# A change to a kernel

A Trainium2 kernel in Tile. Each change is traced through the code before it is run; then its result is given, and at the end why.

## The inputs

From the reference program:

~~~python
D_MODEL = 1024
BATCH = 1
SEQ = 256
DEPTH = 2
N_A_LAYERS = DEPTH // 2
N_B_LAYERS = DEPTH - N_A_LAYERS
N_DENSE = (DEPTH + 1) // 2
N_MOE = DEPTH // 2
CONV_K = 31
N_HEADS = 16
HEAD_DIM = D_MODEL // N_HEADS
MOBA_BLOCK = 256
MOBA_TOPK = 3
Q_CHUNK = 32
D_FF = ((8 * D_MODEL // 3 + 255) // 256) * 256
N_EXPERTS = 8
TOP_K_EXPERTS = 2
D_FF_EXPERT = 7 * D_MODEL // 2
ALPHA = (2.0 * DEPTH) ** 0.25
BETA = (8.0 * DEPTH) ** -0.25
LN_EPS = 1e-5
NEG_INF = -1e30
ADA_INIT = 0.5
kernel_name = "yoco_conformer_moba_deepnorm_moe"
_drawn_inputs = setup_inputs
def setup_inputs(seed: int = 0) -> dict:
    key = jax.random.key(seed)
    ks = jax.random.split(key, 32)
    D = D_MODEL
    def nrm(k, shape, std):
        return jax.random.normal(k, shape, dtype=jnp.float32) * std
    return {
        "x": nrm(ks[0], (BATCH, SEQ, D), 1.0),
        "c": nrm(ks[1], (BATCH, D), 1.0),
        "ada_w": nrm(ks[2], (DEPTH, D, 6 * D), ADA_INIT * D ** -0.5),
        "ada_b": nrm(ks[3], (DEPTH, 6 * D), 0.01),
        "ln_g": 1.0 + nrm(ks[4], (DEPTH, 2, D), 0.05),
        "ln_b": nrm(ks[5], (DEPTH, 2, D), 0.01),
        "conv_in_w": nrm(ks[6], (N_A_LAYERS, D, 2 * D), D ** -0.5),
        "conv_in_b": nrm(ks[7], (N_A_LAYERS, 2 * D), 0.01),
        "conv_dw_w": nrm(ks[8], (N_A_LAYERS, CONV_K, D), CONV_K ** -0.5),
        "conv_dw_b": nrm(ks[9], (N_A_LAYERS, D), 0.01),
        "conv_norm_g": 1.0 + nrm(ks[10], (N_A_LAYERS, D), 0.05),
        "conv_norm_b": nrm(ks[11], (N_A_LAYERS, D), 0.01),
        "conv_out_w": nrm(ks[12], (N_A_LAYERS, D, D), BETA * D ** -0.5),
        "conv_out_b": nrm(ks[13], (N_A_LAYERS, D), 0.01),
        "kv_ada_w": nrm(ks[14], (D, 2 * D), ADA_INIT * D ** -0.5),
        "kv_ada_b": nrm(ks[15], (2 * D,), 0.01),
        "w_kv": nrm(ks[16], (D, 2 * D), D ** -0.5),
        "w_q": nrm(ks[17], (N_B_LAYERS, D, D), D ** -0.5),
        "w_o": nrm(ks[18], (N_B_LAYERS, D, D), BETA * D ** -0.5),
        "ffn_w13": nrm(ks[19], (N_DENSE, D, 2 * D_FF), D ** -0.5),
        "ffn_w2": nrm(ks[20], (N_DENSE, D_FF, D), BETA * D_FF ** -0.5),
        "router_w": nrm(ks[21], (N_MOE, D, N_EXPERTS), D ** -0.5),
        "router_b": nrm(ks[22], (N_MOE, N_EXPERTS), 0.01),
        "moe_w13": nrm(ks[23], (N_MOE, N_EXPERTS, D, 2 * D_FF_EXPERT), D ** -0.5),
        "moe_w2": nrm(ks[24], (N_MOE, N_EXPERTS, D_FF_EXPERT, D), BETA * D_FF_EXPERT ** -0.5),
    }
def setup_inputs(seed=0):
    import zlib
    import numpy as np
    out = dict(_drawn_inputs(seed))
    spreads = {}
    factors = {'ada_b': 3.382,
     'conv_in_b': 5.185,
     'conv_dw_b': 4.795,
     'conv_norm_g': 2.732,
     'conv_norm_b': 20.804,
     'conv_out_b': 3.24,
     'kv_ada_b': 5.922,
     'router_b': 3.058}
    for name, (base, spread) in spreads.items():
        noise = np.random.default_rng([zlib.crc32(name.encode()), seed]).standard_normal(out[name].shape)
        drawn = base * np.exp(spread * noise) if base else spread * noise
        out[name] = jnp.asarray(drawn.astype(out[name].dtype))
    for name, factor in factors.items():
        out[name] = (out[name] * factor).astype(out[name].dtype)
    return out
~~~

## The kernel

This version passes the check below. Parts that the changes do not touch are left out, as marked.

~~~python
import math
from contextlib import ExitStack
import numpy as np
import concourse.bass as bass
import concourse.tile as tile
from concourse import mybir
from concourse.masks import make_identity
from concourse._compat import with_exitstack
F32 = mybir.dt.float32
F32R = mybir.dt.float32r
I32 = mybir.dt.int32
U32 = mybir.dt.uint32
AF = mybir.ActivationFunctionType
ALU = mybir.AluOpType
AX = mybir.AxisListType
P = 128
D = 1024
KB = D // P
S = 256
NT = S // P
CK = 31
H = 16
DH = 64
FF = 2816
NE = 8
FE = 3584
CAP = 128
ALPHA = (2.0 * 2) ** 0.25
EPS = 1e-5
SLOPES = [2.0 ** (-8.0 * (h + 1) / H) for h in range(H)]
MASKED = 2.56e32
_INS = ["x", "c", "ada_w", "ada_b", "ln_g", "ln_b", "conv_in_w", "conv_in_b", "conv_dw_w", "conv_dw_b",
        "conv_norm_g", "conv_norm_b", "conv_out_w", "conv_out_b", "kv_ada_w", "kv_ada_b", "w_kv", "w_q",
        "w_o", "ffn_w13", "ffn_w2", "router_w", "router_b", "moe_w13", "moe_w2"]
PE_CONV_BLOCKS = (2, 5, 7)
@with_exitstack
def build(ctx: ExitStack, tc: tile.TileContext, a: dict, dbg: dict | None = None):
    nc = tc.nc
    cpool = ctx.enter_context(tc.tile_pool(name="cpool", bufs=1))
    wraw = ctx.enter_context(tc.tile_pool(name="wraw", bufs=6))
    wsp = ctx.enter_context(tc.tile_pool(name="wsp", bufs=3))
    act = ctx.enter_context(tc.tile_pool(name="act", bufs=1))
    tmp = ctx.enter_context(tc.tile_pool(name="tmp", bufs=2))
    small = ctx.enter_context(tc.tile_pool(name="small", bufs=2))
    psum = ctx.enter_context(tc.tile_pool(name="psum", bufs=4, space=bass.MemoryType.PSUM))
    def dump(name, ap):
        if dbg is not None and name in dbg:
            nc.sync.dma_start(dbg[name], ap)
    def mmps(name, shape=(P, 512)):
        t = psum.tile([P, 512], F32, tag="mm", name=name)
        return t
    def accps(name):
        return psum.tile([P, 512], F32, tag="acc", name=name)
    ident = cpool.tile([P, P], F32, name="ident")
    make_identity(nc, ident)
    ones = cpool.tile([P, P], F32, name="ones")
    nc.gpsimd.memset(ones[:], 1.0)
    sel = cpool.tile([P, 4, P], F32, name="sel")
    nc.gpsimd.memset(sel[:], 0.0)
    for g in range(4):
        nc.gpsimd.memset(sel[32 * g:32 * g + 1, g, :], 1.0)
    def load(src, shape, name):
        t = wraw.tile([P] + list(shape), F32, tag="raw", name=name)
        nc.sync.dma_start(t[:], src)
        return t
    def split(raw, shape, name):
        hi = wsp.tile([P] + list(shape), F32R, tag="whi", name=name + "_h")
        lo = wsp.tile([P] + list(shape), F32R, tag="wlo", name=name + "_l")
        nc.scalar.activation(hi[:], raw[:], AF.Copy)
        nc.vector.tensor_tensor(lo[:], raw[:], hi[:].bitcast(F32), op=ALU.subtract)
        return hi, lo
    def wtile(src, shape, name):
        return split(load(src, shape, name), shape, name)
    def mm3(out, l, r, start, stop):
        (lh, ll), (rh, rl) = l, r
        nc.tensor.matmul(out, lh, rh, start=start, stop=False)
        nc.tensor.matmul(out, ll, rh, start=False, stop=False)
        nc.tensor.matmul(out, lh, rl, start=False, stop=stop)
    rows = tmp.tile([112, P], F32, tag="h32", name="rows")
# ... lines 80 to 88 left out
    xtm = act.tile([P, NT, D], F32, tag="xtm", name="xtm")
    nc.scalar.dma_start(xtm[:], a["x"][0].rearrange("(t p) d -> p t d", p=P))
    dwrows = tmp.tile([124, 2, P], F32, tag="g32", name="dwrows")
    nc.gpsimd.dma_start(dwrows[:], a["conv_dw_w"][0].rearrange("j (k p) -> (j k) p", p=P)
                        .rearrange("(u r) p -> r u p", u=2))
    cols = cpool.tile([P, 112], F32, name="cols")
    ps = mmps("ps_cols")
    nc.tensor.transpose(ps[:, :112], rows[:], ident[:112, :112])
    nc.vector.tensor_copy(cols[:], ps[:, :112])
    C_IN_B, C_DW_B, C_NG, C_NB, C_LNG, C_LNB = 8, 24, 32, 40, 48, 80
    cact = cpool.tile([P, KB], F32, name="cact")
    nc.scalar.activation(cact[:], cols[:, 0:KB], AF.Silu)
    crep = cpool.tile([P, KB, 32], F32, name="crep")
    nc.vector.tensor_copy(crep[:], cact[:, :, None].to_broadcast([P, KB, 32]))
    dwT = cpool.tile([P, CK * KB], F32, name="dwT")
    ps = mmps("ps_dw")
    for u in range(2):
        nc.tensor.transpose(ps[:, u * 124:(u + 1) * 124], dwrows[:, u, :], ident[:124, :124])
    nc.vector.tensor_copy(dwT[:], ps[:, :248])
    def ada(w, b, name):
        bias = tmp.tile([P, 512], F32, tag="adab", name=name + "_b", bufs=1)
        nc.gpsimd.dma_start(bias[:], b.rearrange("(g n) -> g n", g=4)[:, None, :].to_broadcast([4, 32, 512]))
        ps = accps(name + "_ps")
        for k in range(KB):
            raw = load(w[k * P:(k + 1) * P, :], [2048], f"{name}_w{k}")
            for g in range(4):
                nc.tensor.matmul(ps[32 * g:32 * g + 32, :], crep[:, k, :], raw[:, g * 512:(g + 1) * 512],
                                 start=(k == 0), stop=(k == KB - 1))
        e = small.tile([P, 512], F32, tag="adae", name=name + "_e", bufs=2)
        nc.vector.tensor_tensor(e[:], ps[:], bias[:], op=ALU.add)
        return e
    def ada_cols(e, name):
        c = small.tile([P, 16], F32, tag="adac", name=name + "_c", bufs=6)
        ps = mmps(name + "_tr")
        for m in range(4):
            nc.tensor.transpose(ps[:, m * P:(m + 1) * P], e[:, m * P:(m + 1) * P], ident[:])
        nc.vector.tensor_copy(c[:].rearrange("p (g m) -> p g m", g=4),
                              ps[:].rearrange("p (m g r) -> p g m r", m=4, g=4)[:, :, :, 0])
        return c
    def gate_row(e, half, name):
        r = act.tile([P, D], F32, tag="grow", name=name, bufs=1)
        for n in range(2):
            ps = mmps(f"{name}_ps{n}")
            nc.tensor.matmul(ps[:], sel[:, 2 * half + n, :], e[:], start=True, stop=True)
            nc.scalar.activation(r[:, n * 512:(n + 1) * 512], ps[:], AF.Copy, bias=1.0)
        return r
    def row_bcast(src, name, tag="row", bufs=1):
        r = act.tile([P, D], F32, tag=tag, name=name, bufs=bufs)
        nc.gpsimd.dma_start(r[:], src[None, :].to_broadcast([P, D]))
        return r
    def affine(sc, sh, ln, name):
        A = small.tile([P, KB], F32, tag="affA", name=name + "_A", bufs=4)
        B = small.tile([P, KB], F32, tag="affB", name=name + "_B", bufs=4)
        if ln is None:
            nc.vector.tensor_scalar(A[:], sc, 1.0, None, op0=ALU.add)
            nc.vector.tensor_copy(B[:], sh)
        else:
            g = cols[:, C_LNG + 8 * ln:C_LNG + 8 * ln + 8]
            b = cols[:, C_LNB + 8 * ln:C_LNB + 8 * ln + 8]
            nc.vector.scalar_tensor_tensor(A[:], sc, 1.0, g, op0=ALU.add, op1=ALU.mult)
            nc.vector.scalar_tensor_tensor(B[:], sc, 1.0, b, op0=ALU.add, op1=ALU.mult)
            nc.vector.tensor_tensor(B[:], B[:], sh, op=ALU.add)
        return A, B
    def pair8(name, tag, shape=(KB, S)):
        n = {"ab": 2, "cd": 4}[tag]
        return [act.tile([P] + list(shape), F32R, tag=tag, name=f"{name}_{u}", bufs=n) for u in "hl"]
    def to_hT(src, affs, name, want32=False):
        outs = []
        for i in range(len(affs)):
            outs.append(pair8(f"{name}{i}", "cd" if i else "ab"))
        for q in range(KB // 2):
            ps = mmps(f"{name}_tr{q}")
            for j in range(2):
                for t in range(NT):
                    k = 2 * q + j
                    nc.tensor.transpose(ps[:, j * S + t * P:j * S + (t + 1) * P],
                                        src[:, t, k * P:(k + 1) * P], ident[:])
            for (A, B), (hh, hl) in zip(affs, outs):
                h32 = tmp.tile([P, 2, S], F32, tag="h32", name=f"{name}_f{q}")
                for j in range(2):
                    k = 2 * q + j
                    nc.vector.tensor_scalar(h32[:, j, :], ps[:, j * S:(j + 1) * S], A[:, k:k + 1], B[:, k:k + 1],
                                            op0=ALU.mult, op1=ALU.add)
                nc.scalar.activation(hh[:, 2 * q:2 * q + 2, :], h32[:], AF.Copy)
                nc.vector.tensor_tensor(hl[:, 2 * q:2 * q + 2, :], h32[:], hh[:, 2 * q:2 * q + 2, :].bitcast(F32),
                                        op=ALU.subtract)
        return outs
    def rstd_of(var, name, n=1):
        if n == 1:
            w = small.tile([P, 3, n], F32, tag="lnw", name=name + "_w", bufs=4)
        else:
            w = tmp.tile([P, 3, n], F32, tag="gm", name=name + "_w")
        v, t, r = w[:, 0], w[:, 1], w[:, 2]
        nc.vector.tensor_scalar(v, var, EPS, None, op0=ALU.add)
        nc.scalar.activation(t, v, AF.Sqrt)
        nc.vector.reciprocal(r, t)
        nc.vector.tensor_tensor(t, r, r, op=ALU.mult)
        nc.vector.tensor_tensor(t, t, v, op=ALU.mult)
        nc.vector.tensor_scalar(t, t, -0.5, 1.5, op0=ALU.mult, op1=ALU.add)
        nc.vector.tensor_tensor(r, r, t, op=ALU.mult)
        return r
    def post_ln(acc, G, XB, name):
        xhat = XB if acc is None else act.tile([P, NT, D], F32, tag="big0", name=name)
        for t in range(NT):
            st = small.tile([P, 2, 6], F32, tag="bnst", name=f"{name}_st{t}")
            for n in range(2):
                sl = slice(n * 512, (n + 1) * 512)
                if acc is not None:
                    nc.vector.tensor_tensor(xhat[:, t, sl], acc[t][n][:], G[:, sl], op=ALU.mult)
                    nc.vector.tensor_tensor(xhat[:, t, sl], xhat[:, t, sl], XB[:, t, sl], op=ALU.add)
                nc.vector.bn_stats(st[:, n, :], xhat[:, t, sl])
            mv = small.tile([P, 2], F32, tag="bnmv", name=f"{name}_mv{t}")
            nc.vector.bn_aggr(mv[:], st[:])
            r = rstd_of(mv[:, 1:2], f"{name}_{t}")
            nc.vector.tensor_scalar(xhat[:, t, :], xhat[:, t, :], mv[:, 0:1], r, op0=ALU.subtract, op1=ALU.mult)
        return xhat
    def next_xb(xhat, ln, name):
        l, i = divmod(ln, 2)
        xb = act.tile([P, NT, D], F32, tag="xtm", name=name)
        g = row_bcast(a["ln_g"][l, i], f"{name}_g")
        gb = g[:, None, :].to_broadcast([P, NT, D])
        nc.vector.scalar_tensor_tensor(xb[:], xhat[:], ALPHA, gb, op0=ALU.mult, op1=ALU.mult)
        b = row_bcast(a["ln_b"][l, i], f"{name}_b")
        bb = b[:, None, :].to_broadcast([P, NT, D])
        nc.vector.scalar_tensor_tensor(xb[:], bb, ALPHA, xb[:], op0=ALU.mult, op1=ALU.add)
        return xb
    def proj_tm(hT, w, name):
        acc = [[accps(f"{name}_a{t}{n}") for n in range(2)] for t in range(NT)]
        for q in range(KB // 2):
            wh, wl = wtile(w[2 * q * P:(2 * q + 2) * P, :].rearrange("(k p) n -> p k n", p=P), [2, D],
                           f"{name}_w{q}")
            for j in range(2):
                k = 2 * q + j
                for t in range(NT):
                    ts = slice(t * P, (t + 1) * P)
                    for n in range(2):
                        ns = slice(n * 512, (n + 1) * 512)
                        mm3(acc[t][n][:], (hT[0][:, k, ts], hT[1][:, k, ts]), (wh[:, j, ns], wl[:, j, ns]),
                            k == 0, k == KB - 1)
        return acc
    def colchunk(w, c0, width, name):
        r = []
        for q in range(2):
            r.append(wtile(w[q * 512:(q + 1) * 512, c0:c0 + width].rearrange("(k p) n -> p k n", p=P),
                           [4, width], f"{name}{q}"))
        return r
    def dmajor(out, wt, f0, hT):
        for k in range(KB):
            wh, wl = wt[k // 4]
            fs = slice(f0, f0 + P)
            mm3(out, (wh[:, k % 4, fs], wl[:, k % 4, fs]), (hT[0][:, k, :], hT[1][:, k, :]), k == 0, k == KB - 1)
    aw, ab = a["ada_w"], a["ada_b"]
    def ada_group(l, g, name):
        return ada(aw[l, :, g * 2048:(g + 1) * 2048], ab[l, g * 2048:(g + 1) * 2048], name)
    e00 = ada_group(0, 0, "e00")
    c00 = ada_cols(e00, "c00")
    aff = affine(c00[:, 8:16], c00[:, 0:8], None, "aff0")
    (hT,) = to_hT(xtm, [aff], "h0")
    U = act.tile([P, KB, S + CK - 1], F32, tag="big0", name="U")
    nc.gpsimd.memset(U[:, :, 0:CK - 1], 0.0)
    dw = act.tile([P, KB, S], F32, tag="cd", name="dw", bufs=4)
    win = a["conv_in_w"][0]
    def conv_block(i):
        if i in PE_CONV_BLOCKS:
            dgs = [act.tile([P, 16, P], F32, tag="cd", name=f"dg{i}_{u}", bufs=4) for u in range(2)]
            for j in range(CK):
                nc.gpsimd.tensor_scalar(dgs[j // 16][:, j % 16, :], ident[:], dwT[:, j * KB + i:j * KB + i + 1], None, op0=ALU.mult)
            ps = accps(f"cv{i}")
            for j in range(CK):
                nc.tensor.matmul(ps[:, :S], dgs[j // 16][:, j % 16, :], U[:, i, j:j + S], start=(j == 0), stop=(j == CK - 1))
            nc.scalar.activation(dw[:, i, :], ps[:, :S], AF.Identity, bias=cols[:, C_DW_B + i:C_DW_B + i + 1])
        else:
            nc.vector.tensor_scalar(dw[:, i, :], U[:, i, 0:S], dwT[:, i:i + 1], cols[:, C_DW_B + i:C_DW_B + i + 1],
                                    op0=ALU.mult, op1=ALU.add)
            for j in range(1, CK):
                nc.vector.scalar_tensor_tensor(dw[:, i, :], U[:, i, j:j + S], dwT[:, j * KB + i:j * KB + i + 1],
                                               dw[:, i, :], op0=ALU.mult, op1=ALU.add)
    for ch in range(2):
        wa = colchunk(win, ch * 512, 512, f"cia{ch}")
        wg = colchunk(win, D + ch * 512, 512, f"cig{ch}")
        for j in range(4):
            i = ch * 4 + j
            ps = mmps(f"ci{i}")
            dmajor(ps[:, 0:S], wa, j * P, hT)
            dmajor(ps[:, S:2 * S], wg, j * P, hT)
            sg = tmp.tile([P, S], F32, tag="h32", name=f"sg{i}")
            nc.scalar.activation(sg[:], ps[:, S:2 * S], AF.Sigmoid,
                                 bias=cols[:, C_IN_B + 8 + i:C_IN_B + 9 + i])
            nc.vector.scalar_tensor_tensor(U[:, i, CK - 1:], ps[:, 0:S], cols[:, C_IN_B + i:C_IN_B + i + 1], sg[:],
                                           op0=ALU.add, op1=ALU.mult)
        for j in range(4):
            conv_block(ch * 4 + j)
    dump("U", U[:, :, CK - 1:])
    dump("dw", dw[:])
    e01 = ada_group(0, 1, "e01")
    G01 = gate_row(e01, 0, "G01")
    c01 = ada_cols(e01, "c01")
    inv = cpool.tile([P, P], F32, name="inv")
    nc.gpsimd.memset(inv[:], 1.0 / D)
    psm = mmps("cn_mean")
    for k in range(KB):
        nc.tensor.matmul(psm[:, :S], inv[:], dw[:, k, :], start=(k == 0), stop=(k == KB - 1))
    sq = act.tile([P, KB, S], F32, tag="cd", name="sq", bufs=4)
    psv = mmps("cn_var")
    for k in range(KB):
        nc.vector.tensor_tensor(dw[:, k, :], dw[:, k, :], psm[:, :S], op=ALU.subtract)
        nc.scalar.activation(sq[:, k, :], dw[:, k, :], AF.Square)
        nc.tensor.matmul(psv[:, :S], inv[:], sq[:, k, :], start=(k == 0), stop=(k == KB - 1))
    rc = rstd_of(psv[:, :S], "cn", n=S)
    zh, zl = pair8("z", "ab")
    for k in range(KB):
        nc.vector.tensor_tensor(dw[:, k, :], dw[:, k, :], rc, op=ALU.mult)
        z32 = tmp.tile([P, S], F32, tag="h32", name=f"z{k}")
        nc.scalar.activation(z32[:], dw[:, k, :], AF.Silu, scale=cols[:, C_NG + k:C_NG + k + 1],
                             bias=cols[:, C_NB + k:C_NB + k + 1])
        nc.vector.tensor_copy(zh[:, k, :], z32[:])
        nc.vector.tensor_tensor(zl[:, k, :], z32[:], zh[:, k, :].bitcast(F32), op=ALU.subtract)
    bout = row_bcast(a["conv_out_b"][0], "bout")
    nc.vector.tensor_tensor(bout[:], bout[:], G01[:], op=ALU.mult)
    nc.vector.scalar_tensor_tensor(xtm[:], xtm[:], ALPHA, bout[:, None, :].to_broadcast([P, NT, D]),
                                   op0=ALU.mult, op1=ALU.add)
    acc = proj_tm((zh, zl), a["conv_out_w"][0], "cout")
    xh0 = post_ln(acc, G01, xtm, "xh0")
    dump("xh0", xh0[:])
    e02 = ada_group(0, 2, "e02")
    c02 = ada_cols(e02, "c02")
    G02 = gate_row(e02, 1, "G02")
    (hT,) = to_hT(xh0, [affine(c02[:, 0:8], c01[:, 8:16], 0, "aff1")], "h1")
    xb = next_xb(xh0, 0, "xb1")
    w13, w2 = a["ffn_w13"][0], a["ffn_w2"][0]
    acc = [[accps(f"ff_a{t}{n}") for n in range(2)] for t in range(NT)]
    def ffn_up(c0, width):
        wa = colchunk(w13, c0, width, f"fa{c0}")
        wb = colchunk(w13, FF + c0, width, f"fb{c0}")
        nb = width // P
        gt = act.tile([P, 2, nb, S], F32R, tag="cd", name=f"gt{c0}", bufs=4)
        gh, gl = gt[:, 0], gt[:, 1]
        for q in range(nb // 2):
            pa, pb = mmps(f"pa{c0}_{q}"), mmps(f"pb{c0}_{q}")
            for j in range(2):
                dmajor(pa[:, j * S:(j + 1) * S], wa, (2 * q + j) * P, hT)
            for j in range(2):
                dmajor(pb[:, j * S:(j + 1) * S], wb, (2 * q + j) * P, hT)
            s = tmp.tile([P, 512], F32, tag="h32", name=f"s{c0}_{q}")
            g = tmp.tile([P, 512], F32, tag="g32", name=f"g{c0}_{q}")
            nc.scalar.activation(s[:], pa[:], AF.Silu)
            nc.vector.tensor_tensor(g[:], s[:], pb[:], op=ALU.mult)
            ghq = gh[:, 2 * q:2 * q + 2, :].rearrange("p k s -> p (k s)")
            glq = gl[:, 2 * q:2 * q + 2, :].rearrange("p k s -> p (k s)")
            nc.scalar.activation(ghq, g[:], AF.Copy)
            nc.vector.tensor_tensor(glq, g[:], ghq.bitcast(F32), op=ALU.subtract)
        return c0, nb, gh, gl
    def ffn_down(c0, nb, gh, gl):
        for q in range(nb // 2):
            r0 = c0 + 2 * q * P
            wh, wl = wtile(w2[r0:r0 + 2 * P, :].rearrange("(k p) n -> p k n", p=P), [2, D], f"f2_{r0}")
            for j in range(2):
                fb = 2 * q + j
                for t in range(NT):
                    ts = slice(t * P, (t + 1) * P)
                    for n in range(2):
                        ns = slice(n * 512, (n + 1) * 512)
                        mm3(acc[t][n][:], (gh[:, fb, ts], gl[:, fb, ts]), (wh[:, j, ns], wl[:, j, ns]),
                            r0 + j * P == 0, r0 + j * P == FF - P)
    pend = None
    for c0 in range(0, FF, 512):
        nxt = ffn_up(c0, min(512, FF - c0))
        if pend is not None:
            ffn_down(*pend)
        pend = nxt
    ffn_down(*pend)
    xh1 = post_ln(acc, G02, xb, "xh1")
    dump("xh1", xh1[:])
    ekv = ada(a["kv_ada_w"], a["kv_ada_b"], "ekv")
    ckv = ada_cols(ekv, "ckv")
    e10 = ada_group(1, 0, "e10")
    c10 = ada_cols(e10, "c10")
    hkv, hq = to_hT(xh1, [affine(ckv[:, 8:16], ckv[:, 0:8], 1, "affkv"),
                          affine(c10[:, 8:16], c10[:, 0:8], 1, "affq")], "h2")
    xb = next_xb(xh1, 1, "xb2")
    e11 = ada_group(1, 1, "e11")
    G11 = gate_row(e11, 0, "G11")
    c11 = ada_cols(e11, "c11")
    qT = act.tile([P, KB, S], F32, tag="big0", name="qT")
    kT = act.tile([P, KB, S], F32, tag="cd", name="kT", bufs=4)
    V = act.tile([P, NT, D], F32, tag="cd", name="V", bufs=4)
    wkv, wq, wo = a["w_kv"], a["w_q"][0], a["w_o"][0]
    for ch in range(2):
        for w, hh, dst, sc in ((wq, hq, qT, DH ** -0.5), (wkv, hkv, kT, 1.0)):
            wt = colchunk(w, ch * 512, 512, f"qk{ch}{'q' if dst is qT else 'k'}")
            for q in range(2):
                ps = mmps(f"qkps{ch}{q}")
                for j in range(2):
                    dmajor(ps[:, j * S:(j + 1) * S], wt, (2 * q + j) * P, hh)
                b0 = ch * 4 + 2 * q
                nc.scalar.activation(dst[:, b0:b0 + 2, :].rearrange("p k s -> p (k s)"), ps[:], AF.Copy, scale=sc)
    acc = proj_tm(hkv, wkv[:, D:2 * D], "vproj")
    for t in range(NT):
        for n in range(2):
            nc.scalar.activation(V[:, t, n * 512:(n + 1) * 512], acc[t][n][:], AF.Copy)
    SP = [(0, P), (P, P + S)]
    dist = act.tile([P, P + S], F32, tag="dist", name="dist")
    for t in range(NT):
        ds = dist[:, SP[t][0]:SP[t][1]]
        w = SP[t][1] - SP[t][0]
        nc.gpsimd.iota(ds, pattern=[[-1, w]], base=t * P, channel_multiplier=1, allow_small_or_imprecise_dtypes=True)
        nc.gpsimd.affine_select(out=ds, in_=ds, pattern=[[-1, w]], compare_op=ALU.is_ge, fill=MASKED,
                                base=t * P, channel_multiplier=1)
    oh, ol = pair8("o", "ab")
    for hb in range(KB):
        sc = act.tile([P, 2, P + S], F32, tag="cd", name=f"sc{hb}", bufs=4)
        mx = small.tile([P, NT, 2], F32, tag="mx", name=f"mx{hb}")
        sm = small.tile([P, NT, 2], F32, tag="sm", name=f"sm{hb}")
# ... lines 402 to 409 left out
        for t, (c0, c1) in enumerate(SP):
# ... lines 411 to 416 left out
        PT = tmp.tile([P, 2, S + P], F32, tag="gm", name=f"PT{hb}")
        psT = [mmps(f"psT{hb}_{u}") for u in range(2)]
        for t, (c0, c1) in enumerate(SP):
# ... lines 420 to 424 left out
        for u in range(2):
            nc.scalar.activation(PT[:, u, :], psT[u][:, :S + P], AF.Copy)
            us = slice(u * DH, (u + 1) * DH)
            vs = slice((2 * hb + u) * DH, (2 * hb + u + 1) * DH)
            nc.tensor.matmul(pso[us, 0:S], V[:, 0, vs], PT[:, u, 0:S], start=True, stop=False)
            nc.tensor.matmul(pso[us, P:S], V[:, 1, vs], PT[:, u, S:S + P], start=False, stop=True)
        nc.scalar.activation(oh[:, hb, :], pso[:, :S], AF.Copy)
        nc.vector.tensor_tensor(ol[:, hb, :], pso[:, :S], oh[:, hb, :].bitcast(F32), op=ALU.subtract)
    acc = proj_tm((oh, ol), wo, "wo")
    xh2 = post_ln(acc, G11, xb, "xh2")
    dump("xh2", xh2[:])
    e12 = ada_group(1, 2, "e12")
    c12 = ada_cols(e12, "c12")
    G12 = gate_row(e12, 1, "G12")
    A, B = affine(c12[:, 0:8], c11[:, 8:16], 2, "aff3")
    rw = act.tile([P, KB, NE], F32, tag="rw", name="rw")
    nc.gpsimd.dma_start(rw[:], a["router_w"][0].rearrange("(k p) e -> p k e", p=P))
    rb = act.tile([P, NE], F32, tag="rb", name="rb")
    nc.gpsimd.dma_start(rb[:], a["router_b"][0][None, :].to_broadcast([P, NE]))
    psl = accps("logits")
    for q in range(KB // 2):
        ps = mmps(f"r_tr{q}")
# ... lines 447 to 450 left out
        h32 = tmp.tile([P, 2, S], F32, tag="h32", name=f"r_f{q}")
# ... lines 452 to 462 left out
    lg = small.tile([P, NT, NE], F32, tag="lg", name="lg", bufs=1)
# ... lines 464 to 466 left out
    top = small.tile([P, NT, 8], F32, tag="top", name="top", bufs=1)
    tix = small.tile([P, NT, 8], U32, tag="tix", name="tix", bufs=1)
# ... lines 469 to 471 left out
    tif = small.tile([P, NT, 8], F32, tag="tif", name="tif", bufs=1)
    nc.vector.tensor_copy(tif[:], tix[:])
    w01 = small.tile([P, 2, NT], F32, tag="w01", name="w01", bufs=1)
# ... lines 475 to 479 left out
    ioe = small.tile([P, CAP], F32, tag="ioe", name="ioe", bufs=1)
    nc.gpsimd.iota(ioe[:], pattern=[[1, CAP]], base=0, channel_multiplier=0, allow_small_or_imprecise_dtypes=True)
    M = small.tile([P, NT, NE], F32, tag="M", name="M", bufs=1)
    gates = small.tile([P, NT, NE], F32, tag="gates", name="gates", bufs=1)
    m1 = small.tile([P, NT, NE], F32, tag="m1", name="m1", bufs=1)
# ... lines 485 to 492 left out
    tri = cpool.tile([P, P], F32, name="tri")
# ... lines 494 to 502 left out
    pos = small.tile([P, NT, NE], F32, tag="pos", name="pos", bufs=1)
    nc.vector.tensor_scalar(m1[:], M[:], -4096.0, 4096.0, op0=ALU.mult, op1=ALU.add)
    nc.vector.tensor_tensor(pos[:], m1[:], psp[:, 0:2 * NE].rearrange("p (t e) -> p t e", t=NT), op=ALU.add)
    pos2 = small.tile([P, NT, NE], F32, tag="pos2", name="pos2", bufs=1)
    nc.vector.tensor_scalar(pos2[:], pos[:], -float(CAP), None, op0=ALU.add)
    cmax = small.tile([P, 1], F32, tag="cmax", name="cmax", bufs=1)
    nc.vector.tensor_reduce(cmax[:], psn[:, 0:NE], axis=AX.X, op=ALU.max)
    cmi = small.tile([P, 1], I32, tag="cmi", name="cmi", bufs=1)
    nc.vector.tensor_copy(cmi[:], cmax[:])
    def gather(e0, n, posx, name):
        oneh = tmp.tile([P, NT, n, CAP], F32R, tag="oneh", name=name + "_P", bufs=1)
# ... lines 514 to 517 left out
        outs = []
        for i in range(n):
            xe = act.tile([P, 2, KB, CAP], F32R, tag="cd", name=f"{name}_x{i}", bufs=4)
            outs.append([xe[:, 0], xe[:, 1], None])
        for k in range(KB):
# ... lines 523 to 528 left out
            x32 = tmp.tile([P, n, CAP], F32, tag="h32", name=f"{name}_f{k}")
# ... lines 530 to 535 left out
        for i in range(n):
# ... lines 537 to 539 left out
            pt = act.tile([P, S], F32R, tag="pt", name=f"{name}_pt{i}", bufs=3)
# ... lines 541 to 543 left out
    def exp_up(e, j, xe):
        w = a["moe_w13"][0, e]
        wa = colchunk(w, j * 512, 512, f"ea{e}_{j}_")
        pa = mmps(f"epa{e}_{j}")
# ... lines 548 to 550 left out
        wb = colchunk(w, FE + j * 512, 512, f"eb{e}_{j}_")
        pb = mmps(f"epb{e}_{j}")
# ... lines 553 to 555 left out
        s = tmp.tile([P, 512], F32, tag="h32", name=f"es{e}_{j}")
        g = tmp.tile([P, 512], F32, tag="g32", name=f"eg{e}_{j}")
# ... lines 558 to 562 left out
        gt = tmp.tile([P, 2, 4, CAP], F32R, tag="gm", name=f"egt{e}_{j}")
        gh, gl = gt[:, 0], gt[:, 1]
# ... lines 565 to 568 left out
    oacc = {}
    def exp_down(e, j, gh, gl):
        if j == 0:
            oacc[e] = [accps(f"eo{e}_{n}") for n in range(2)]
# ... lines 573 to 583 left out
    def combine(e, pt):
        o = oacc.pop(e)
        for n in range(2):
            ns = slice(n * 512, (n + 1) * 512)
            og = tmp.tile([P, 512], F32, tag="h32", name=f"og{e}_{n}")
            nc.vector.tensor_tensor(og[:], o[n][:], G12[:, ns], op=ALU.mult)
            gm = tmp.tile([P, 2, 512], F32R, tag="gm", name=f"om{e}_{n}")
# ... lines 591 to 599 left out
        pend, xes = None, {}
# ... lines 601 to 624 left out
def kernel(**inputs):
# ... lines 626 to 632 left out
    for name in _INS:
        v = _np.ascontiguousarray(inputs[name])
        arrays[f"in_{name}_dram"] = v
        args[name] = nc.dram_tensor(f"in_{name}_dram", v.shape, _mybir.dt.from_np(v.dtype), kind="ExternalInput").ap()
    args["out"] = nc.dram_tensor("out_0_dram", (1, S, D), F32, kind="ExternalOutput").ap()
# ... lines 638 to 642 left out
~~~

## The check

Each version is built for the chip and then run in the instruction-level simulator with its race detector on. The run must end, and the outputs must be finite and agree with the reference within bounds. A version can fail by a data race, a semaphore race, a deadlock, NaN or inf, wrong values, a read of memory that it has not written, or a refusal by the build. The simulator fills memory that was never written with NaN and refuses most reads of bytes that still belong to an earlier tile. Tile gives a tile its slot at its first write; tiles of one tag take their slots in the order in which the code first writes them, while other ready work may be reordered; a deadlock over slots is found when the kernel is built.

## Change 1, to the kernel above

~~~diff
--- before.py
+++ after.py
@@ -32,7 +32,7 @@
 _INS = ["x", "c", "ada_w", "ada_b", "ln_g", "ln_b", "conv_in_w", "conv_in_b", "conv_dw_w", "conv_dw_b",
         "conv_norm_g", "conv_norm_b", "conv_out_w", "conv_out_b", "kv_ada_w", "kv_ada_b", "w_kv", "w_q",
         "w_o", "ffn_w13", "ffn_w2", "router_w", "router_b", "moe_w13", "moe_w2"]
-PE_CONV_BLOCKS = (2, 5, 7)
+PE_CONV_BLOCKS = (5, 6, 7)
 @with_exitstack
 def build(ctx: ExitStack, tc: tile.TileContext, a: dict, dbg: dict | None = None):
     nc = tc.nc
@@ -46,11 +46,12 @@
     def dump(name, ap):
         if dbg is not None and name in dbg:
             nc.sync.dma_start(dbg[name], ap)
-    def mmps(name, shape=(P, 512)):
-        t = psum.tile([P, 512], F32, tag="mm", name=name)
-        return t
+    def mmps(name):
+        return psum.tile([P, 512], F32, tag="mm", name=name, bufs=3)
     def accps(name):
         return psum.tile([P, 512], F32, tag="acc", name=name)
+    def sideps(name):
+        return psum.tile([P, 512], F32, tag="side", name=name, bufs=1)
     ident = cpool.tile([P, P], F32, name="ident")
     make_identity(nc, ident)
     ones = cpool.tile([P, P], F32, name="ones")
@@ -105,18 +106,24 @@
     for u in range(2):
         nc.tensor.transpose(ps[:, u * 124:(u + 1) * 124], dwrows[:, u, :], ident[:124, :124])
     nc.vector.tensor_copy(dwT[:], ps[:, :248])
-    def ada(w, b, name):
-        bias = tmp.tile([P, 512], F32, tag="adab", name=name + "_b", bufs=1)
-        nc.gpsimd.dma_start(bias[:], b.rearrange("(g n) -> g n", g=4)[:, None, :].to_broadcast([4, 32, 512]))
-        ps = accps(name + "_ps")
-        for k in range(KB):
-            raw = load(w[k * P:(k + 1) * P, :], [2048], f"{name}_w{k}")
-            for g in range(4):
-                nc.tensor.matmul(ps[32 * g:32 * g + 32, :], crep[:, k, :], raw[:, g * 512:(g + 1) * 512],
-                                 start=(k == 0), stop=(k == KB - 1))
-        e = small.tile([P, 512], F32, tag="adae", name=name + "_e", bufs=2)
-        nc.vector.tensor_tensor(e[:], ps[:], bias[:], op=ALU.add)
-        return e
+    class Ada:
+        def __init__(self, w, b, name):
+            self.w, self.name, self.k = w, name, 0
+            self.bias = tmp.tile([P, 512], F32, tag="adab", name=name + "_b", bufs=1)
+            nc.gpsimd.dma_start(self.bias[:], b.rearrange("(g n) -> g n", g=4)[:, None, :].to_broadcast([4, 32, 512]))
+            self.ps = sideps(name + "_ps")
+        def step(self, n=KB):
+            for k in range(self.k, min(KB, self.k + n)):
+                raw = load(self.w[k * P:(k + 1) * P, :], [2048], f"{self.name}_w{k}")
+                for g in range(4):
+                    nc.tensor.matmul(self.ps[32 * g:32 * g + 32, :], crep[:, k, :], raw[:, g * 512:(g + 1) * 512],
+                                     start=(k == 0), stop=(k == KB - 1))
+            self.k = min(KB, self.k + n)
+        def done(self):
+            self.step()
+            e = small.tile([P, 512], F32, tag="adae", name=self.name + "_e", bufs=2)
+            nc.vector.tensor_tensor(e[:], self.ps[:], self.bias[:], op=ALU.add)
+            return e
     def ada_cols(e, name):
         c = small.tile([P, 16], F32, tag="adac", name=name + "_c", bufs=6)
         ps = mmps(name + "_tr")
@@ -156,22 +163,22 @@
         outs = []
         for i in range(len(affs)):
             outs.append(pair8(f"{name}{i}", "cd" if i else "ab"))
-        for q in range(KB // 2):
-            ps = mmps(f"{name}_tr{q}")
-            for j in range(2):
-                for t in range(NT):
-                    k = 2 * q + j
-                    nc.tensor.transpose(ps[:, j * S + t * P:j * S + (t + 1) * P],
-                                        src[:, t, k * P:(k + 1) * P], ident[:])
-            for (A, B), (hh, hl) in zip(affs, outs):
-                h32 = tmp.tile([P, 2, S], F32, tag="h32", name=f"{name}_f{q}")
+        for t in range(NT):
+            ts = slice(t * P, (t + 1) * P)
+            for q in range(KB // 2):
+                ps = mmps(f"{name}_tr{t}{q}")
                 for j in range(2):
                     k = 2 * q + j
-                    nc.vector.tensor_scalar(h32[:, j, :], ps[:, j * S:(j + 1) * S], A[:, k:k + 1], B[:, k:k + 1],
-                                            op0=ALU.mult, op1=ALU.add)
-                nc.scalar.activation(hh[:, 2 * q:2 * q + 2, :], h32[:], AF.Copy)
-                nc.vector.tensor_tensor(hl[:, 2 * q:2 * q + 2, :], h32[:], hh[:, 2 * q:2 * q + 2, :].bitcast(F32),
-                                        op=ALU.subtract)
+                    nc.tensor.transpose(ps[:, j * P:(j + 1) * P], src[:, t, k * P:(k + 1) * P], ident[:])
+                for (A, B), (hh, hl) in zip(affs, outs):
+                    h32 = tmp.tile([P, 2, P], F32, tag="h32", name=f"{name}_f{t}{q}")
+                    for j in range(2):
+                        k = 2 * q + j
+                        nc.vector.tensor_scalar(h32[:, j, :], ps[:, j * P:(j + 1) * P], A[:, k:k + 1], B[:, k:k + 1],
+                                                op0=ALU.mult, op1=ALU.add)
+                    ks = slice(2 * q, 2 * q + 2)
+                    nc.scalar.activation(hh[:, ks, ts], h32[:], AF.Copy)
+                    nc.vector.tensor_tensor(hl[:, ks, ts], h32[:], hh[:, ks, ts].bitcast(F32), op=ALU.subtract)
         return outs
     def rstd_of(var, name, n=1):
         if n == 1:
@@ -180,12 +187,16 @@
             w = tmp.tile([P, 3, n], F32, tag="gm", name=name + "_w")
         v, t, r = w[:, 0], w[:, 1], w[:, 2]
         nc.vector.tensor_scalar(v, var, EPS, None, op0=ALU.add)
-        nc.scalar.activation(t, v, AF.Sqrt)
-        nc.vector.reciprocal(r, t)
-        nc.vector.tensor_tensor(t, r, r, op=ALU.mult)
-        nc.vector.tensor_tensor(t, t, v, op=ALU.mult)
-        nc.vector.tensor_scalar(t, t, -0.5, 1.5, op0=ALU.mult, op1=ALU.add)
-        nc.vector.tensor_tensor(r, r, t, op=ALU.mult)
+        nc.vector.tensor_scalar(t.bitcast(I32), v.bitcast(I32), 1, None, op0=ALU.arith_shift_right)
+        nc.vector.tensor_scalar(r.bitcast(I32), t.bitcast(I32), -1, 0x5F3759DF, op0=ALU.mult, op1=ALU.add)
+        nc.vector.tensor_scalar(v, v, -0.5, None, op0=ALU.mult)
+        for _ in range(3):
+            if n == 1:
+                nc.vector.scalar_tensor_tensor(t, r, v, r, op0=ALU.mult, op1=ALU.mult)
+            else:
+                nc.vector.tensor_tensor(t, r, r, op=ALU.mult)
+                nc.vector.tensor_tensor(t, t, v, op=ALU.mult)
+            nc.vector.scalar_tensor_tensor(r, t, 1.5, r, op0=ALU.add, op1=ALU.mult)
         return r
     def post_ln(acc, G, XB, name):
         xhat = XB if acc is None else act.tile([P, NT, D], F32, tag="big0", name=name)
@@ -212,19 +223,23 @@
         bb = b[:, None, :].to_broadcast([P, NT, D])
         nc.vector.scalar_tensor_tensor(xb[:], bb, ALPHA, xb[:], op0=ALU.mult, op1=ALU.add)
         return xb
+    def rows_tm(acc, g, tiles, nrows):
+        for t in range(NT):
+            ts = slice(t * P, (t + 1) * P)
+            for r0, b0, (wh, wl) in tiles:
+                for j in range(2):
+                    for n in range(2):
+                        ns = slice(n * 512, (n + 1) * 512)
+                        gh, gl = b0[0][:, b0[2] + j, ts], b0[1][:, b0[2] + j, ts]
+                        mm3(acc[t][n][:], (gh, gl), (wh[:, j, ns], wl[:, j, ns]), r0 + j * P == 0,
+                            r0 + j * P == nrows - P)
+    def row_tile(w, r0, name):
+        return wtile(w[r0:r0 + 2 * P, :].rearrange("(k p) n -> p k n", p=P), [2, D], f"{name}{r0}")
     def proj_tm(hT, w, name):
         acc = [[accps(f"{name}_a{t}{n}") for n in range(2)] for t in range(NT)]
-        for q in range(KB // 2):
-            wh, wl = wtile(w[2 * q * P:(2 * q + 2) * P, :].rearrange("(k p) n -> p k n", p=P), [2, D],
-                           f"{name}_w{q}")
-            for j in range(2):
-                k = 2 * q + j
-                for t in range(NT):
-                    ts = slice(t * P, (t + 1) * P)
-                    for n in range(2):
-                        ns = slice(n * 512, (n + 1) * 512)
-                        mm3(acc[t][n][:], (hT[0][:, k, ts], hT[1][:, k, ts]), (wh[:, j, ns], wl[:, j, ns]),
-                            k == 0, k == KB - 1)
+        tiles = [(q * 2 * P, (hT[0], hT[1], 2 * q), row_tile(w, q * 2 * P, name)) for q in range(KB // 2)]
+        for part in (tiles[:1], tiles[1:2], tiles[2:]):
+            rows_tm(acc, None, part, D)
         return acc
     def colchunk(w, c0, width, name):
         r = []
@@ -239,8 +254,8 @@
             mm3(out, (wh[:, k % 4, fs], wl[:, k % 4, fs]), (hT[0][:, k, :], hT[1][:, k, :]), k == 0, k == KB - 1)
     aw, ab = a["ada_w"], a["ada_b"]
     def ada_group(l, g, name):
-        return ada(aw[l, :, g * 2048:(g + 1) * 2048], ab[l, g * 2048:(g + 1) * 2048], name)
-    e00 = ada_group(0, 0, "e00")
+        return Ada(aw[l, :, g * 2048:(g + 1) * 2048], ab[l, g * 2048:(g + 1) * 2048], name)
+    e00 = ada_group(0, 0, "e00").done()
     c00 = ada_cols(e00, "c00")
     aff = affine(c00[:, 8:16], c00[:, 0:8], None, "aff0")
     (hT,) = to_hT(xtm, [aff], "h0")
@@ -264,111 +279,130 @@
                 nc.vector.scalar_tensor_tensor(dw[:, i, :], U[:, i, j:j + S], dwT[:, j * KB + i:j * KB + i + 1],
                                                dw[:, i, :], op0=ALU.mult, op1=ALU.add)
     for ch in range(2):
+        wg = colchunk(win, D + ch * 512, 512, f"cig{ch}")
+        sgs = []
+        for q in range(2):
+            ps = mmps(f"cgp{ch}{q}")
+            sg = tmp.tile([P, 2, S], F32, tag="h32", name=f"sg{ch}{q}")
+            for j in range(2):
+                dmajor(ps[:, j * S:(j + 1) * S], wg, (2 * q + j) * P, hT)
+                i = ch * 4 + 2 * q + j
+                nc.scalar.activation(sg[:, j, :], ps[:, j * S:(j + 1) * S], AF.Sigmoid,
+                                     bias=cols[:, C_IN_B + 8 + i:C_IN_B + 9 + i])
+            sgs.append(sg)
         wa = colchunk(win, ch * 512, 512, f"cia{ch}")
-        wg = colchunk(win, D + ch * 512, 512, f"cig{ch}")
-        for j in range(4):
-            i = ch * 4 + j
-            ps = mmps(f"ci{i}")
-            dmajor(ps[:, 0:S], wa, j * P, hT)
-            dmajor(ps[:, S:2 * S], wg, j * P, hT)
-            sg = tmp.tile([P, S], F32, tag="h32", name=f"sg{i}")
-            nc.scalar.activation(sg[:], ps[:, S:2 * S], AF.Sigmoid,
-                                 bias=cols[:, C_IN_B + 8 + i:C_IN_B + 9 + i])
-            nc.vector.scalar_tensor_tensor(U[:, i, CK - 1:], ps[:, 0:S], cols[:, C_IN_B + i:C_IN_B + i + 1], sg[:],
-                                           op0=ALU.add, op1=ALU.mult)
-        for j in range(4):
-            conv_block(ch * 4 + j)
+        for q in range(2):
+            ps = mmps(f"cap{ch}{q}")
+            for j in range(2):
+                dmajor(ps[:, j * S:(j + 1) * S], wa, (2 * q + j) * P, hT)
+                i = ch * 4 + 2 * q + j
+                nc.vector.scalar_tensor_tensor(U[:, i, CK - 1:], ps[:, j * S:(j + 1) * S],
+                                               cols[:, C_IN_B + i:C_IN_B + i + 1], sgs[q][:, j, :],
+                                               op0=ALU.add, op1=ALU.mult)
+    e01 = ada_group(0, 1, "e01").done()
+    G01 = gate_row(e01, 0, "G01")
+    c01 = ada_cols(e01, "c01")
+    for i in range(KB):
+        conv_block(i)
     dump("U", U[:, :, CK - 1:])
     dump("dw", dw[:])
-    e01 = ada_group(0, 1, "e01")
-    G01 = gate_row(e01, 0, "G01")
-    c01 = ada_cols(e01, "c01")
     inv = cpool.tile([P, P], F32, name="inv")
     nc.gpsimd.memset(inv[:], 1.0 / D)
+    NS = 4
     psm = mmps("cn_mean")
+    for k in range(NS):
+        nc.tensor.matmul(psm[:, :S], inv[:], dw[:, k, :], start=(k == 0), stop=(k == NS - 1))
+    cs = tmp.tile([P, 3, S], F32, tag="gm", name="cn_s")
+    nc.vector.tensor_scalar(cs[:, 0, :], psm[:, :S], float(D) / (NS * P), None, op0=ALU.mult)
+    psm, psv = accps("cn_m"), accps("cn_v")
     for k in range(KB):
+        nc.vector.tensor_tensor(dw[:, k, :], dw[:, k, :], cs[:, 0, :], op=ALU.subtract)
+        sq = tmp.tile([P, S], F32, tag="h32", name=f"sq{k}")
+        nc.scalar.activation(sq[:], dw[:, k, :], AF.Square)
         nc.tensor.matmul(psm[:, :S], inv[:], dw[:, k, :], start=(k == 0), stop=(k == KB - 1))
-    sq = act.tile([P, KB, S], F32, tag="cd", name="sq", bufs=4)
-    psv = mmps("cn_var")
-    for k in range(KB):
-        nc.vector.tensor_tensor(dw[:, k, :], dw[:, k, :], psm[:, :S], op=ALU.subtract)
-        nc.scalar.activation(sq[:, k, :], dw[:, k, :], AF.Square)
-        nc.tensor.matmul(psv[:, :S], inv[:], sq[:, k, :], start=(k == 0), stop=(k == KB - 1))
-    rc = rstd_of(psv[:, :S], "cn", n=S)
+        nc.tensor.matmul(psv[:, :S], inv[:], sq[:], start=(k == 0), stop=(k == KB - 1))
+    nc.vector.tensor_copy(cs[:, 1, :], psm[:, :S])
+    nc.vector.tensor_tensor(cs[:, 2, :], cs[:, 1, :], cs[:, 1, :], op=ALU.mult)
+    nc.vector.tensor_tensor(cs[:, 2, :], psv[:, :S], cs[:, 2, :], op=ALU.subtract)
+    rc = rstd_of(cs[:, 2, :], "cn", n=S)
     zh, zl = pair8("z", "ab")
     for k in range(KB):
+        nc.vector.tensor_tensor(dw[:, k, :], dw[:, k, :], cs[:, 1, :], op=ALU.subtract)
         nc.vector.tensor_tensor(dw[:, k, :], dw[:, k, :], rc, op=ALU.mult)
         z32 = tmp.tile([P, S], F32, tag="h32", name=f"z{k}")
         nc.scalar.activation(z32[:], dw[:, k, :], AF.Silu, scale=cols[:, C_NG + k:C_NG + k + 1],
                              bias=cols[:, C_NB + k:C_NB + k + 1])
-        nc.vector.tensor_copy(zh[:, k, :], z32[:])
+        nc.scalar.activation(zh[:, k, :], z32[:], AF.Copy)
         nc.vector.tensor_tensor(zl[:, k, :], z32[:], zh[:, k, :].bitcast(F32), op=ALU.subtract)
     bout = row_bcast(a["conv_out_b"][0], "bout")
     nc.vector.tensor_tensor(bout[:], bout[:], G01[:], op=ALU.mult)
     nc.vector.scalar_tensor_tensor(xtm[:], xtm[:], ALPHA, bout[:, None, :].to_broadcast([P, NT, D]),
                                    op0=ALU.mult, op1=ALU.add)
     acc = proj_tm((zh, zl), a["conv_out_w"][0], "cout")
+    e02 = ada_group(0, 2, "e02").done()
+    c02 = ada_cols(e02, "c02")
+    G02 = gate_row(e02, 1, "G02")
     xh0 = post_ln(acc, G01, xtm, "xh0")
     dump("xh0", xh0[:])
-    e02 = ada_group(0, 2, "e02")
-    c02 = ada_cols(e02, "c02")
-    G02 = gate_row(e02, 1, "G02")
     (hT,) = to_hT(xh0, [affine(c02[:, 0:8], c01[:, 8:16], 0, "aff1")], "h1")
     xb = next_xb(xh0, 0, "xb1")
     w13, w2 = a["ffn_w13"][0], a["ffn_w2"][0]
     acc = [[accps(f"ff_a{t}{n}") for n in range(2)] for t in range(NT)]
     def ffn_up(c0, width):
-        wa = colchunk(w13, c0, width, f"fa{c0}")
-        wb = colchunk(w13, FF + c0, width, f"fb{c0}")
         nb = width // P
         gt = act.tile([P, 2, nb, S], F32R, tag="cd", name=f"gt{c0}", bufs=4)
         gh, gl = gt[:, 0], gt[:, 1]
+        ss = []
+        wa = colchunk(w13, c0, width, f"fa{c0}")
         for q in range(nb // 2):
-            pa, pb = mmps(f"pa{c0}_{q}"), mmps(f"pb{c0}_{q}")
+            ps = mmps(f"fap{c0}_{q}")
             for j in range(2):
-                dmajor(pa[:, j * S:(j + 1) * S], wa, (2 * q + j) * P, hT)
+                dmajor(ps[:, j * S:(j + 1) * S], wa, (2 * q + j) * P, hT)
+            ss.append(tmp.tile([P, 512], F32, tag="h32", name=f"s{c0}_{q}"))
+            nc.scalar.activation(ss[q][:], ps[:], AF.Silu)
+        wb = colchunk(w13, FF + c0, width, f"fb{c0}")
+        for q in range(nb // 2):
+            ps = mmps(f"fbp{c0}_{q}")
             for j in range(2):
-                dmajor(pb[:, j * S:(j + 1) * S], wb, (2 * q + j) * P, hT)
-            s = tmp.tile([P, 512], F32, tag="h32", name=f"s{c0}_{q}")
+                dmajor(ps[:, j * S:(j + 1) * S], wb, (2 * q + j) * P, hT)
             g = tmp.tile([P, 512], F32, tag="g32", name=f"g{c0}_{q}")
-            nc.scalar.activation(s[:], pa[:], AF.Silu)
-            nc.vector.tensor_tensor(g[:], s[:], pb[:], op=ALU.mult)
+            nc.vector.tensor_tensor(g[:], ss[q][:], ps[:], op=ALU.mult)
             ghq = gh[:, 2 * q:2 * q + 2, :].rearrange("p k s -> p (k s)")
-            glq = gl[:, 2 * q:2 * q + 2, :].rearrange("p k s -> p (k s)")
             nc.scalar.activation(ghq, g[:], AF.Copy)
-            nc.vector.tensor_tensor(glq, g[:], ghq.bitcast(F32), op=ALU.subtract)
-        return c0, nb, gh, gl
-    def ffn_down(c0, nb, gh, gl):
-        for q in range(nb // 2):
-            r0 = c0 + 2 * q * P
-            wh, wl = wtile(w2[r0:r0 + 2 * P, :].rearrange("(k p) n -> p k n", p=P), [2, D], f"f2_{r0}")
-            for j in range(2):
-                fb = 2 * q + j
-                for t in range(NT):
-                    ts = slice(t * P, (t + 1) * P)
-                    for n in range(2):
-                        ns = slice(n * 512, (n + 1) * 512)
-                        mm3(acc[t][n][:], (gh[:, fb, ts], gl[:, fb, ts]), (wh[:, j, ns], wl[:, j, ns]),
-                            r0 + j * P == 0, r0 + j * P == FF - P)
-    pend = None
-    for c0 in range(0, FF, 512):
+            nc.vector.tensor_tensor(gl[:, 2 * q:2 * q + 2, :].rearrange("p k s -> p (k s)"), g[:],
+                                    ghq.bitcast(F32), op=ALU.subtract)
+        return [(c0 + 2 * q * P, (gh, gl, 2 * q)) for q in range(nb // 2)]
+    def ffn_down(parts):
+        rows_tm(acc, None, [(r0, b0, row_tile(w2, r0, "f2_")) for r0, b0 in parts], FF)
+    bgs = [Ada(a["kv_ada_w"], a["kv_ada_b"], "ekv"), None]
+    pend = []
+    for i, c0 in enumerate(range(0, FF, 512)):
         nxt = ffn_up(c0, min(512, FF - c0))
-        if pend is not None:
-            ffn_down(*pend)
-        pend = nxt
-    ffn_down(*pend)
+        if i in (1, 2):
+            bgs[0].step(4)
+        if i == 2:
+            ekv = bgs[0].done()
+            ckv = ada_cols(ekv, "ckv")
+            bgs[1] = ada_group(1, 0, "e10")
+        if i in (3, 4):
+            bgs[1].step(4)
+        if i == 4:
+            e10 = bgs[1].done()
+            c10 = ada_cols(e10, "c10")
+        while len(pend) > 1:
+            ffn_down([pend.pop(0)])
+        pend += nxt
+    while len(pend) > 2:
+        ffn_down([pend.pop(0)])
+    ffn_down(pend)
+    e11 = ada_group(1, 1, "e11").done()
+    G11 = gate_row(e11, 0, "G11")
+    c11 = ada_cols(e11, "c11")
     xh1 = post_ln(acc, G02, xb, "xh1")
     dump("xh1", xh1[:])
-    ekv = ada(a["kv_ada_w"], a["kv_ada_b"], "ekv")
-    ckv = ada_cols(ekv, "ckv")
-    e10 = ada_group(1, 0, "e10")
-    c10 = ada_cols(e10, "c10")
     hkv, hq = to_hT(xh1, [affine(ckv[:, 8:16], ckv[:, 0:8], 1, "affkv"),
                           affine(c10[:, 8:16], c10[:, 0:8], 1, "affq")], "h2")
     xb = next_xb(xh1, 1, "xb2")
-    e11 = ada_group(1, 1, "e11")
-    G11 = gate_row(e11, 0, "G11")
-    c11 = ada_cols(e11, "c11")
     qT = act.tile([P, KB, S], F32, tag="big0", name="qT")
     kT = act.tile([P, KB, S], F32, tag="cd", name="kT", bufs=4)
     V = act.tile([P, NT, D], F32, tag="cd", name="V", bufs=4)
@@ -383,6 +417,8 @@
                 b0 = ch * 4 + 2 * q
                 nc.scalar.activation(dst[:, b0:b0 + 2, :].rearrange("p k s -> p (k s)"), ps[:], AF.Copy, scale=sc)
     acc = proj_tm(hkv, wkv[:, D:2 * D], "vproj")
+    e12 = ada_group(1, 2, "e12").done()
+    c12 = ada_cols(e12, "c12")
     for t in range(NT):
         for n in range(2):
             nc.scalar.activation(V[:, t, n * 512:(n + 1) * 512], acc[t][n][:], AF.Copy)
@@ -433,8 +469,6 @@
     acc = proj_tm((oh, ol), wo, "wo")
     xh2 = post_ln(acc, G11, xb, "xh2")
     dump("xh2", xh2[:])
-    e12 = ada_group(1, 2, "e12")
-    c12 = ada_cols(e12, "c12")
     G12 = gate_row(e12, 1, "G12")
     A, B = affine(c12[:, 0:8], c11[:, 8:16], 2, "aff3")
     rw = act.tile([P, KB, NE], F32, tag="rw", name="rw")
~~~

### Trace

1. The hunks, in order:
 - `PE_CONV_BLOCKS` becomes (5, 6, 7): `dg` tiles in tag `cd`, `cv` in tag `acc`.
 - `mmps` drops its `shape` argument and has bufs=3. New tag `side` has bufs=1.
 - `ada` becomes class `Ada` with `step` and `done`: tags `adab`, `side`, `raw`, `adae`.
 - `to_hT` loops over t outside q: `mm`, `h32`.
 - `rstd_of` uses an integer seed and three Newton trips.
 - `rows_tm` and `row_tile` serve `proj_tm` and the FFN: `raw`, `whi`, `wlo`, `acc`.
 - The conv input runs gates first, with `sg` in `h32`. All conv blocks follow `e01`.
 - The conv norm is shifted: `cs` in `gm`, `cn_m` and `cn_v` in `acc`, `sq` in `h32`.
 - `e02`/`G02` and `e11`/`G11` move before `post_ln`. `ekv` and `e10` are stepped inside the FFN. `e12` and `c12` move before the `V` copies.
 - The FFN pends by 256-row parts.

2. PSUM space. `mm` 3 + `acc` 4 (pool default) + `side` 1 = 8 banks of one [P, 512] F32 tile each. The Trainium skill's PSUM page gives 8 banks of 2 KiB. Exactly full, and it fits. Every printed `mmps` call passes only a name.

3. Three `mm` banks instead of four: does any printed place hold four? `ffn_up` writes `fap` q=0, then q=1, each freed by its Silu, then `fbp`. Conv writes `cgp` twice, each freed by two sigmoids, then `cap`. Attention holds `psT` twice, and its score tiles are in left-out lines. gather, combine and the experts are partly left out as well, so their peak cannot be counted here. No printed place needs four.

4. `wsp` has 3 slots per tag. `proj_tm` writes four splits before its first matmul is coded: `tiles = [... row_tile(w, q * 2 * P, name)) for q in range(KB // 2)]`. Does the fourth block for ever? Tiles 0, 1, 2 take the slots. Tile 3 waits for tile 0, whose last readers are in `rows_tm(acc, None, tiles[:1], D)`. Those matmuls need only tile 0, so they are ready and run. Then tile 3 gets the slot. Part `tiles[2:]` reads tiles 2 and 3, both resident. A single part of all four with t outermost would need tile 3 before releasing tile 0; the split into parts avoids this. The fourth raw load waits in one of 6 `raw` slots. No cycle.

5. Accumulation flags. For `proj_tm`, r0 = 0, 256, 512, 768. Start is true at r0=0, j=0 for each (t, n). Stop is true at 768+128=896=D-P. Each acc[t][n] is its own bank, so one start cannot clear another group. The activation index is `b0[2] + j` = 2q+j, which is right for rows r0+jP.

6. FFN pending by hand.
 - i=0: pend=[0, 256].
 - i=1: down 0; pend=[256, 512, 768].
 - i=2: down 256 and 512; pend=[768, 1024, 1280].
 - i=4 ends with [1792, 2048, 2304].
 - i=5 (width 256): down 1792 and 2048; pend=[2304, 2560].
 - The last call takes both, two weight tiles in 3 slots.
 - Stop at 2560+128=2688=FF-P. Every row part occurs once, in order. At most three `gt` tiles are live against 4 `cd` slots.
 - `ss` holds two `h32` tiles in 2 slots, both read by `g` before the next pair; nothing in between takes `h32`.

7. `Ada` stepping. `ekv`: i=1 does k 0..3, i=2 does 4..7, and `done` loops over an empty range. `e10`: i=3 and i=4 likewise. Only one `side` tile is in flight: `e10` is built after `bgs[0].done()`. Its bias in `adab` (1 slot) waits for the `ekv` add, which is already coded and does not need it. The four matmuls go to four quadrants, and `first_mm` clears only its bank × quadrant by the Trainium skill's PSUM page, so they stay independent.

8. `G02 = gate_row(...)` is now coded before `post_ln(acc, G01, ...)`, and `grow` has bufs=1. Is this a slot deadlock? `G02`'s first write waits for `G01`'s release, after the `nc.vector.tensor_tensor(xhat..., G[:, sl])` reads. Those need `acc`, `G01` and `xtm`, none of which depend on `G02`. Meanwhile `G02_ps0` and `G02_ps1` hold two `mm` banks, and `post_ln` takes none. The new `rstd_of` has no ScalarE step, and a blocked write does not hold other ready work when the order is built. The next `mm` user, `h1_tr`, comes after `post_ln` and finds a bank. The wait resolves.

9. The same question for `G11` against `G02`: `G11_ps0/1` take two banks, `c11_tr` the third, which its copy releases. `post_ln` for `xh1` needs only the FFN banks, `G02` and `xb`. Resolved. `G12` stays after `xh2`.

10. `adac` (6 slots): `c12` is the seventh and takes `c00`'s place, last read by `aff0`. `c11`, read at `aff3`, remains.

11. `rstd_of`. The shift reads `v` before `v` is scaled by -0.5. The second integer op computes 0x5F3759DF - t. By the Trainium skill's VectorE page, integer operands are converted to fp32 and are exact only below 2^24. With t near 5e8 and a result near 1e9, rounding costs tens of units, about 1e-5 relative in the seed, under the seed's own 3%. The three trips give about 2e-3, 5e-6, then fp32 rounding. For n=1, `(r * v) * r` with `v` a [P, 1] pointer gives -0.5·var·r²; adding 1.5 and multiplying by r is Newton's step. For n=S the two `tensor_tensor` lines give the same. The shift amount is the integer immediate 1 on I32 views of both operands; its raw-bit encoding is the builder's matter and remains a small risk. All views sit in one F32 tile, with `t` and `r` written before they are read.

12. Conv norm. `inv` is 1/1024; four blocks times `float(D) / (NS * P)` = 2 gives the mean of 512 channels, used as a shift. After it, `cn_m` is the mean of shifted data and `cn_v` the mean square. The variance is the difference, and `dw` loses `cs[:, 1, :]` later. Algebraically this equals the old norm, and the shift limits cancellation. `cs` and `cn_w` fill the 2 `gm` slots at 3 KiB each; no third `gm` tile comes before `z` is done. `cn_v`'s subtraction has one PSUM input, the other being SBUF.

13. `to_hT`: `ps[:, j * P:(j + 1) * P]` for j=0, 1 matches `h32` [P, 2, P] and `hh[:, ks, ts]`. Over t and q the whole [KB, S] is written. Conv input: `sgs[q][:, j, :]` pairs with i = ch·4+2q+j on both sides. Weight slots: `wg` 2 + `wa` 2, the fourth waiting only on `wg` matmuls. Two groups share a bank, but the j=0 group ends before j=1 starts.

14. `cd` in the conv: `dw` first, then `dg5_0`, `dg5_1`, `dg6_0`; `dg6_1` waits for `dg5_0`, released by block 5's matmuls. Block 5 reads `U`, `dwT`, `ident` and `cols`, none of which waits for `dg6_1`. `cv5`..`cv7` and `cn_m` fit four `acc` banks, and `cn_v` follows `cv5`'s release.

15. Weighing: no fault is established. The riskiest access is `G02`'s write into the single `grow` slot while `G01` still has a later-coded reader; it is closed by `post_ln` reading only `acc`, `G01` and `xtm`. Remaining doubt lies in `mm` use within left-out lines and in the integer immediates. The forecast is a pass.

Verdict before the run: it passes the check (chance of passing: 82 in 100).

### Result

The version passed the check.

## Why change 1 passed

A near version deadlocked:

~~~text
DeadlockException: Deadlock detected!
Tile xb1_g_1559 (needed by I-1560, InstDMACopy from kernel.py::144) is waiting for a slot of tag 'row' of pool 'act' (bufs=1); all of that tag's slots are held by bout_1249.
Tile cig01_h_267 (needed by I-269, InstActivation from kernel.py::70) is waiting for a slot of tag 'whi' of pool 'wsp' (bufs=3); all of that tag's slots are held by cia00_h_249, cia01_h_255, cig00_h_261.
Tile ci3_427 (needed by I-428, InstMatmult from kernel.py::77) is waiting for a slot of tag 'mm' of pool 'psum' (bufs=3); all of that tag's slots are held by ci0_271, ci1_323, ci2_375.
[cut]
~~~

From that version to this one:

~~~diff
--- before.py
+++ after.py
@@ -280,16 +280,24 @@
                                                dw[:, i, :], op0=ALU.mult, op1=ALU.add)
     for ch in range(2):
+        wg = colchunk(win, D + ch * 512, 512, f"cig{ch}")
+        sgs = []
+        for q in range(2):
+            ps = mmps(f"cgp{ch}{q}")
+            sg = tmp.tile([P, 2, S], F32, tag="h32", name=f"sg{ch}{q}")
+            for j in range(2):
+                dmajor(ps[:, j * S:(j + 1) * S], wg, (2 * q + j) * P, hT)
+                i = ch * 4 + 2 * q + j
+                nc.scalar.activation(sg[:, j, :], ps[:, j * S:(j + 1) * S], AF.Sigmoid,
+                                     bias=cols[:, C_IN_B + 8 + i:C_IN_B + 9 + i])
+            sgs.append(sg)
         wa = colchunk(win, ch * 512, 512, f"cia{ch}")
-        wg = colchunk(win, D + ch * 512, 512, f"cig{ch}")
-        for j in range(4):
-            i = ch * 4 + j
-            ps = mmps(f"ci{i}")
-            dmajor(ps[:, 0:S], wa, j * P, hT)
-            dmajor(ps[:, S:2 * S], wg, j * P, hT)
-            sg = tmp.tile([P, S], F32, tag="h32", name=f"sg{i}")
-            nc.scalar.activation(sg[:], ps[:, S:2 * S], AF.Sigmoid,
-                                 bias=cols[:, C_IN_B + 8 + i:C_IN_B + 9 + i])
-            nc.vector.scalar_tensor_tensor(U[:, i, CK - 1:], ps[:, 0:S], cols[:, C_IN_B + i:C_IN_B + i + 1], sg[:],
-                                           op0=ALU.add, op1=ALU.mult)
+        for q in range(2):
+            ps = mmps(f"cap{ch}{q}")
+            for j in range(2):
+                dmajor(ps[:, j * S:(j + 1) * S], wa, (2 * q + j) * P, hT)
+                i = ch * 4 + 2 * q + j
+                nc.vector.scalar_tensor_tensor(U[:, i, CK - 1:], ps[:, j * S:(j + 1) * S],
+                                               cols[:, C_IN_B + i:C_IN_B + i + 1], sgs[q][:, j, :],
+                                               op0=ALU.add, op1=ALU.mult)
     e01 = ada_group(0, 1, "e01").done()
     G01 = gate_row(e01, 0, "G01")
@@ -342,21 +350,26 @@
     acc = [[accps(f"ff_a{t}{n}") for n in range(2)] for t in range(NT)]
     def ffn_up(c0, width):
-        wa = colchunk(w13, c0, width, f"fa{c0}")
-        wb = colchunk(w13, FF + c0, width, f"fb{c0}")
         nb = width // P
         gt = act.tile([P, 2, nb, S], F32R, tag="cd", name=f"gt{c0}", bufs=4)
         gh, gl = gt[:, 0], gt[:, 1]
+        ss = []
+        wa = colchunk(w13, c0, width, f"fa{c0}")
         for q in range(nb // 2):
-            g = tmp.tile([P, 2, S], F32, tag="g32", name=f"g{c0}_{q}")
+            ps = mmps(f"fap{c0}_{q}")
             for j in range(2):
-                ps = mmps(f"up{c0}_{q}{j}")
-                dmajor(ps[:, 0:S], wa, (2 * q + j) * P, hT)
-                dmajor(ps[:, S:2 * S], wb, (2 * q + j) * P, hT)
-                s = tmp.tile([P, S], F32, tag="h32", name=f"s{c0}_{q}{j}")
-                nc.scalar.activation(s[:], ps[:, 0:S], AF.Silu)
-                nc.vector.tensor_tensor(g[:, j, :], s[:], ps[:, S:2 * S], op=ALU.mult)
-            nc.scalar.activation(gh[:, 2 * q:2 * q + 2, :], g[:], AF.Copy)
-            nc.vector.tensor_tensor(gl[:, 2 * q:2 * q + 2, :], g[:], gh[:, 2 * q:2 * q + 2, :].bitcast(F32),
-                                    op=ALU.subtract)
+                dmajor(ps[:, j * S:(j + 1) * S], wa, (2 * q + j) * P, hT)
+            ss.append(tmp.tile([P, 512], F32, tag="h32", name=f"s{c0}_{q}"))
+            nc.scalar.activation(ss[q][:], ps[:], AF.Silu)
+        wb = colchunk(w13, FF + c0, width, f"fb{c0}")
+        for q in range(nb // 2):
+            ps = mmps(f"fbp{c0}_{q}")
+            for j in range(2):
+                dmajor(ps[:, j * S:(j + 1) * S], wb, (2 * q + j) * P, hT)
+            g = tmp.tile([P, 512], F32, tag="g32", name=f"g{c0}_{q}")
+            nc.vector.tensor_tensor(g[:], ss[q][:], ps[:], op=ALU.mult)
+            ghq = gh[:, 2 * q:2 * q + 2, :].rearrange("p k s -> p (k s)")
+            nc.scalar.activation(ghq, g[:], AF.Copy)
+            nc.vector.tensor_tensor(gl[:, 2 * q:2 * q + 2, :].rearrange("p k s -> p (k s)"), g[:],
+                                    ghq.bitcast(F32), op=ALU.subtract)
         return [(c0 + 2 * q * P, (gh, gl, 2 * q)) for q in range(nb // 2)]
     def ffn_down(parts):
~~~

The most fragile place is the conv input under `mm` with `bufs=3` and `wsp` with `bufs=3`. In the near version `wa` and `wg` make four `whi` tiles. `cig01_h` waits for a slot held by `cia00_h`, whose last reader is the `wa` matmul group into `ci3`. `ci3` waits for a bank held by `ci0`, `ci1` and `ci2`. Those banks are freed only after matmuls that read `cig01_h`, so the cycle closes. The message names the `whi` and `mm` links. The `row` wait on `bout` is likely downstream.

The original kernel has the same lines and three `whi` slots. There the fourth `mm` bank let `ci3` take its `wa` matmuls and release `cia00_h`; this change takes that bank away.

The passing version codes both `dmajor(..., wg, ...)` passes before `wa = colchunk(...)`. The last `cig` reader is the `cgp` q=1 group, which needs no `wa` tile, and the sigmoids free the `cgp` banks into two `h32` slots. The fourth `whi` tile therefore waits only on work that can finish. `ffn_up` has the same order through `fap`, `ss` and `fbp`. Whether the near version's `ffn_up` would deadlock on its own was not run.

The rule that decides it comes from the message: a tile waits while all slots of its tag are held.

The trace in hindsight. The forecast was right. Step 13 decided it: "`wg` 2 + `wa` 2, the fourth waiting only on `wg` matmuls", with step 3 counting `cgp` and `cap` banks and step 6 the two `ss` tiles in two `h32` slots. Recounted, these hold, as do the eight PSUM banks, the pend lists and the seven `adac` tiles. One side remark in step 4 does not hold: a single part of all four tiles would not need tile 3 before releasing tile 0, because the t=1 matmuls on tile 0 go to their own `acc` banks and are ready work that may run first, as the `wa` matmuls into `ci3` do in the original kernel. The split into parts is therefore not shown to be what prevents a deadlock, and the step's conclusion of no cycle stands without it. The trace did not note that four `whi` tiles in three slots had relied on the fourth `mm` bank in the old order. Step 3 left `mm` use in left-out lines open, and step 11 left the integer immediates to the builder; the pass settles both for the build and simulator, not for the chip."}

To carry over. When a change lowers the buffer count of a PSUM tag, recheck each loop whose weight tiles outnumber their slots: the last reader of some weight tile that holds a slot must be able to get its bank without waiting for the newest weight tile.
